# A change to a kernel

A Trainium2 kernel in raw Bass. Each change is traced through the code before it is run; then its result is given, and at the end why.

## The inputs

From the reference program:

~~~python
D_MODEL = 1024
BATCH = 1
SEQ = 256
DEPTH = 1
DEC_BATCH = 1
DEC_SEQ = 2048
PAST_LEN = 128
N_ATTN_HEADS = 4
QK_DIM = 64
V_DIM = 2 * QK_DIM
ATTN_WIDTH = N_ATTN_HEADS * V_DIM
QK_WIDTH = N_ATTN_HEADS * 2 * QK_DIM
N_FOURIER_GROUPS = 4
FOURIER_GROUP_DIM = 128
FOURIER_WIDTH = N_FOURIER_GROUPS * FOURIER_GROUP_DIM
MIX_WIDTH = ATTN_WIDTH + FOURIER_WIDTH
IN_WIDTH = 2 * QK_WIDTH + ATTN_WIDTH + FOURIER_WIDTH
D_FF = -(-8 * D_MODEL // (3 * 256)) * 256
ROPE_THETA = 10000.0
Q_BLOCK = 128
LN_EPS = 1e-5
ALPHA = (2 * DEPTH) ** 0.25
BETA = (8 * DEPTH) ** -0.25
N_MOD = 6
kernel_name = 'hymba_fnet_diffattn_deepnorm_encoder'
_drawn_inputs = setup_inputs
def setup_inputs(seed: int = 0) -> dict:
    key = jax.random.key(seed)
    ks = jax.random.split(key, 24)
    nrm = lambda k, shape, s: jax.random.normal(k, shape, jnp.float32) * s
    w_in = nrm(ks[4], (DEPTH, D_MODEL, IN_WIDTH), D_MODEL ** -0.5)
    v_scale = jnp.concatenate([jnp.ones((2 * QK_WIDTH,), jnp.float32),
                               jnp.full((ATTN_WIDTH,), BETA, jnp.float32),
                               jnp.ones((FOURIER_WIDTH,), jnp.float32)])
    w_in = w_in * v_scale
    return {
        'x_prompt': nrm(ks[0], (BATCH, SEQ, D_MODEL), 1.0),
        'x_sample': nrm(ks[1], (DEC_BATCH, DEC_SEQ, D_MODEL), 1.0),
        'c_prompt': nrm(ks[2], (BATCH, D_MODEL), 1.0),
        'c_sample': nrm(ks[3], (DEC_BATCH, D_MODEL), 1.0),
        'w_ada': nrm(ks[5], (DEPTH, D_MODEL, N_MOD * D_MODEL), 0.1 * D_MODEL ** -0.5),
        'b_ada': nrm(ks[6], (DEPTH, N_MOD * D_MODEL), 0.01),
        'w_in': w_in,
        'lambda_q1': nrm(ks[7], (DEPTH, QK_DIM), 0.1),
        'lambda_k1': nrm(ks[8], (DEPTH, QK_DIM), 0.1),
        'lambda_q2': nrm(ks[9], (DEPTH, QK_DIM), 0.1),
        'lambda_k2': nrm(ks[10], (DEPTH, QK_DIM), 0.1),
        'subln_g': 1.0 + nrm(ks[11], (DEPTH, V_DIM), 0.02),
        'w_fourier': nrm(ks[12], (DEPTH, N_FOURIER_GROUPS, FOURIER_GROUP_DIM, FOURIER_GROUP_DIM), FOURIER_GROUP_DIM ** -0.5),
        'w_out': nrm(ks[13], (DEPTH, MIX_WIDTH, D_MODEL), BETA * MIX_WIDTH ** -0.5),
        'ln1_g': 1.0 + nrm(ks[14], (DEPTH, D_MODEL), 0.02),
        'ln1_b': nrm(ks[15], (DEPTH, D_MODEL), 0.02),
        'w_gate': nrm(ks[16], (DEPTH, D_MODEL, D_FF), BETA * D_MODEL ** -0.5),
        'w_up': nrm(ks[17], (DEPTH, D_MODEL, D_FF), BETA * D_MODEL ** -0.5),
        'w_down': nrm(ks[18], (DEPTH, D_FF, D_MODEL), BETA * D_FF ** -0.5),
        'ln2_g': 1.0 + nrm(ks[19], (DEPTH, D_MODEL), 0.02),
        'ln2_b': nrm(ks[20], (DEPTH, D_MODEL), 0.02),
    }
def setup_inputs(seed=0):
    import zlib
    import numpy as np
    out = dict(_drawn_inputs(seed))
    spreads = {}
    factors = {'lambda_q1': 31.712,
     'lambda_k1': 49.64,
     'lambda_q2': 24.467,
     'lambda_k2': 38.392,
     'subln_g': 61.69,
     'ln1_g': 23.651,
     'ln1_b': 23.459,
     'ln2_g': 23.545,
     'ln2_b': 24.214,
     'w_gate': 4.852,
     'w_up': 4.733,
     'w_down': 4.731}
    for name, (base, spread) in spreads.items():
        noise = np.random.default_rng([zlib.crc32(name.encode()), seed]).standard_normal(out[name].shape)
        drawn = base * np.exp(spread * noise) if base else spread * noise
        out[name] = __import__('jax').numpy.asarray(drawn.astype(out[name].dtype))
    for name, factor in factors.items():
        out[name] = (out[name] * factor).astype(out[name].dtype)
    return out
~~~

## The kernel

This version passes the check below. Parts that the changes do not touch are left out, as marked.

~~~python
from contextlib import ExitStack
import concourse.bass as bass
from concourse import mybir
F32 = mybir.dt.float32
F32R = mybir.dt.float32r
ALU = mybir.AluOpType
ACT = mybir.ActivationFunctionType
AX_X = mybir.AxisListType.X
P = 128
D = 1024
KD = D // P
PROMPT, SAMPLE = 256, 2048
PT, ST = PROMPT // P, SAMPLE // P
NT = PT + ST
HEADS, QK, MAPS = 4, 64, 2
GROUPS = 4
WIDTH = 2048
MOD = 6 * D
FF = 2816
FT = FF // P
EPS = 1e-5
F32_MAX = 3.4028234663852886e38
ALPHA = 2 ** 0.25
LAMBDA_INIT = 0.8 - 0.6
BLOCK_TILES = 6
SH1, SC1, G1, SH2, SC2, G2 = range(6)
class Scope:
    def __init__(self, nc, ctx, tag):
        self.nc, self.ctx, self.tag = nc, ctx, tag
        self.sems = []
        ctx.callback(self.release)
    def sb(self, name, shape, dt=F32):
        return self.ctx.enter_context(self.nc.sbuf_tensor(f"{self.tag}_{name}", shape, dt))
    def ps(self, name, shape, dt=F32):
        return self.ctx.enter_context(self.nc.psum_tensor(f"{self.tag}_{name}", shape, dt))
    def sem(self, name):
        self.sems.append(self.nc.alloc_semaphore(f"{self.tag}_{name}"))
        return self.sems[-1]
    def release(self):
        if self.sems:
            self.nc.clear_and_free_semaphores(self.sems)
            self.nc.all_engine_barrier()
class Chain:
    def __init__(self, eng):
        self.eng = eng
    def step(self, ins):
        return ins
    def wait(self):
        self.eng.drain()
def over_tiles(eng, body, chains=(), per_tile=()):
    body(0, 0)
    body(1, 1)
    starts = [c.base + c.n for c in chains]
    with eng.Fori(0, (NT - 4) // 2) as j:
        for c, s, k in zip(chains, starts, per_tile):
            c.base, c.n = s + 2 * k * j, 0
        body(2 + 2 * j, 0)
        body(3 + 2 * j, 1)
        for c, k in zip(chains, per_tile):
            assert c.n == 2 * k, (c.n, k)
    for c, s, k in zip(chains, starts, per_tile):
        c.base, c.n = s + (NT - 4) * k, 0
    body(NT - 2, 0)
    body(NT - 1, 1)
def at(t, n):
    return not isinstance(t, int) or t >= n
def last(t):
    return isinstance(t, int) and t == NT - 1
# ... lines 69 to 92 stand in the diff
        RING, HALF, NCH = 4, MOD // 2, MOD // 2 // 512
        wa = s.sb("wa", [P, RING, HALF])
        c_in = s.sb("c_in", [P, KD, 2])
        c_silu = s.sb("c_silu", [P, KD, 2])
        bias = s.sb("bias", [2, MOD])
        rows = s.sb("rows", [2, MOD])
        lam_v = s.sb("lam_v", [1, 4, QK])
        lam_p = s.sb("lam_p", [1, 2, QK])
        lam_s = s.sb("lam_s", [1, 8])
        exp_work = s.sb("exp_work", [1, 4, 2])
        exp_bits = s.sb("exp_bits", [1, 2], mybir.dt.int32)
        acc = s.ps("acc", [2, NCH, 512])
        cols = s.ps("cols", [P, 32, 2])
        lamb = s.ps("lamb", [P, 512])
        in_landed, c_landed, silu_done = s.sem("in_landed"), s.sem("c_landed"), s.sem("silu_done")
        w_landed = [s.sem(f"w_landed{i}") for i in range(RING)]
        w_used, rows_done = s.sem("w_used"), s.sem("rows_done")
        cols_done = s.sem("cols_done")
        lam_diff, lamb_done, stored = s.sem("lam_diff"), s.sem("lamb_done"), s.sem("stored")
        dve_step, kept = s.sem("dve_step"), s.sem("kept")
        chunks = [(h, k) for h in range(2) for k in range(KD)]
        block = ctx.enter_context(nc.Block())
        @block.sync
        def _(sp):
            sp.dma_start(c_in[:], cT).then_inc(c_landed, 16)
            for i, (h, k) in enumerate(chunks):
                if i >= RING:
                    sp.wait_ge(w_used, i - RING + 1)
                sp.dma_start(wa[:, i % RING, :],
                             w_ada[k * P:(k + 1) * P, h * HALF:(h + 1) * HALF]).then_inc(w_landed[i % RING], 16)
                if i == 0:
                    for r in range(2):
                        sp.dma_start(bias[r:r + 1, :], b_ada).then_inc(in_landed, 16)
                    sp.dma_start(lam_v[:], lam_in).then_inc(in_landed, 16)
                    sp.dma_start(keep["ident"][:], keep["ident_in"]).then_inc(in_landed, 16)
                    sp.dma_start(keep["subln"][:], keep["subln_in"]).then_inc(in_landed, 16)
            sp.wait_ge(rows_done, 2 * NCH)
            sp.dma_start(mod_rows, rows[:]).then_inc(stored, 16)
            sp.wait_ge(stored, 16)
        @block.scalar
        def _(act):
            act.wait_ge(c_landed, 16)
            nc.scalar.activation(c_silu[:], c_in[:], ACT.Silu).then_inc(silu_done, 1)
        @block.tensor
        def _(pe):
            pe.wait_ge(silu_done, 1)
            for i, (h, k) in enumerate(chunks):
                pe.wait_ge(w_landed[i % RING], 16 * (i // RING + 1))
                if k == 0 and h:
                    pe.wait_ge(rows_done, NCH * h)
                for n in range(NCH):
                    m = nc.tensor.matmul(acc[:, n, :], c_silu[:, k, :], wa[:, i % RING, n * 512:(n + 1) * 512],
                                         start=(k == 0), stop=(k == KD - 1))
                m.then_inc(w_used, 1)
            pe.wait_ge(in_landed, 16 * 5)
            pe.wait_ge(lam_diff, 1)
            pe.wait_ge(kept, 1)
            nc.tensor.matmul(lamb[:, 0:1], keep["ones"][0:1, :], lam_s[:, 5:6], start=True, stop=True).then_inc(lamb_done, 1)
            pe.wait_ge(rows_done, 2 * NCH)
            for n in range(32):
                part = (SH1, SC1, SH2, SC2)[n // KD] * D + (n % KD) * P
                m = nc.tensor.transpose(cols[:, n, :], rows[:, part:part + P], keep["ident"][0:2, 0:2])
            m.then_inc(cols_done, 1)
        @block.vector
        def _(dve):
            chain = Chain(dve)
# ... lines 159 to 163 left out
            nc.vector.tensor_reduce(lam_s[:, 0:2], lam_p[:], AX_X, ALU.add)
            chain.wait()
            exponential(nc, dve, lam_s[:, 2:4], lam_s[:, 0:2], exp_work, exp_bits[:])
            chain.step(nc.vector.tensor_tensor(lam_s[:, 4:5], lam_s[:, 3:4], lam_s[:, 2:3], ALU.subtract))
            chain.wait()
            nc.vector.tensor_scalar(lam_s[:, 5:6], lam_s[:, 4:5], -LAMBDA_INIT, None, ALU.add).then_inc(lam_diff, 1)
            for h in range(2):
                dve.wait_ge(w_used, KD * (h + 1))
                for n in range(NCH):
                    col = slice(h * HALF + n * 512, h * HALF + (n + 1) * 512)
                    nc.vector.tensor_tensor(rows[:, col], acc[:, n, :], bias[:, col], ALU.add).then_inc(rows_done, 1)
# ... lines 175 to 185 left out
            for n in range(4):
                add = 1.0 if n % 2 else 0.0
                nc.vector.tensor_scalar(keep["mod"][:, n * KD:(n + 1) * KD, :], cols[:, n * KD:(n + 1) * KD, :],
                                        add, None, ALU.add)
def project(nc, keep, x, w_in, rope, q_d, k_d, v_d, u_d):
    with ExitStack() as ctx:
# ... lines 192 to 198 left out
        h_hi = s.sb("h_hi", [P, 2, KD, P], F32R)
        h_lo = s.sb("h_lo", [P, 2, KD, P], F32R)
# ... lines 201 to 216 left out
        hhi_done, hlo_done = s.sem("hhi_done"), s.sem("hlo_done")
# ... lines 218 to 268 left out
        def _(act):
            def split_h(t, slot):
                act.wait_ge(h_done, t + 1)
                if at(t, 2):
                    act.wait_ge(chunk_done[3], t - 1)
                nc.scalar.activation(h_hi[:, slot, :, :], h_raw[:], ACT.Copy).then_inc(hhi_done, 1)
# ... lines 275 to 279 left out
            split_h(0, 0)
# ... lines 281 to 283 left out
            def body(t, slot):
                if not last(t):
                    split_h(t + 1, 1 - slot)
# ... lines 287 to 295 left out
        def _(pool):
# ... lines 297 to 299 left out
            def split_l(t, slot):
                pool.wait_ge(hhi_done, t + 1)
                if at(t, 2):
                    pool.wait_ge(chunk_done[3], t - 1)
                nc.gpsimd.tensor_tensor(h_lo[:, slot, :, :], h_raw[:], h_hi[:, slot, :, :].bitcast(F32),
                                        ALU.subtract).then_inc(hlo_done, 1)
            rstd(0, 0)
            split_l(0, 0)
            def body(t, slot):
# ... lines 309 to 313 left out
                for c in (0, 1):
                    pool.wait_ge(turned_done, 2 * t + c + 1)
                    nc.gpsimd.tensor_tensor(out[:, 0, c * 512:(c + 1) * 512], turned[:, c, 0, :], turned[:, c, 1, :],
                                            ALU.add).then_inc(qk_out, 1)
            over_tiles(pool, body)
        @block.tensor
        def _(pe):
# ... lines 321 to 327 left out
            def products(c, k, slot):
                cols = slice(c * 512, (c + 1) * 512)
                nc.tensor.matmul(acc[:, c, :], h_hi[:, slot, k, :], w_hi[:, k, cols], start=(k == 0), stop=False)
                nc.tensor.matmul(acc[:, c, :], h_hi[:, slot, k, :], w_lo[:, k, cols], start=False, stop=False)
                return nc.tensor.matmul(acc[:, c, :], h_lo[:, slot, k, :], w_hi[:, k, cols], start=False,
# ... lines 333 to 341 left out
            def body(t, slot):
                if not last(t):
                    transposes(t + 1, 1 - slot)
                pe.wait_ge(hlo_done, t + 1)
# ... lines 346 to 366 left out
        def _(dve):
            chain = Chain(dve)
            def norm(t, slot):
# ... lines 370 to 377 left out
                nc.vector.tensor_scalar(mv[:, slot, 2:3], mv[:, slot, 1:2], EPS, None, ALU.add).then_inc(var_done, 1)
                dve.wait_ge(rstd_done, t + 1)
                nc.vector.tensor_scalar(x_n[:, slot, :], x_in[:, slot, :], mv[:, slot, 0:1], mv[:, slot, 3:4],
                                        ALU.subtract, ALU.mult).then_inc(xn_done, 1)
# ... lines 382 to 384 left out
            def modulate(t, slot):
                g = 0 if isinstance(t, int) and t < PT else 1
                dve.wait_ge(tp_done, t + 1)
                if at(t, 1):
                    dve.wait_ge(hlo_done, t)
                for k in range(KD):
                    ins = nc.vector.tensor_scalar(h_raw[:, k, :], tp[:, k, :], keep["mod"][:, KD + k, g:g + 1],
                                                  keep["mod"][:, k, g:g + 1], ALU.mult, ALU.add)
# ... lines 393 to 395 left out
            for k in range(KD):
                dve.wait_ge(w_hi_done, k + 1)
                nc.vector.tensor_tensor(w_lo[:, k, :], w_raw[:, k % 2, :], w_hi[:, k, :].bitcast(F32),
                                        ALU.subtract).then_inc(w_lo_done, 1)
# ... lines 400 to 460 left out
def attention_sample(nc, keep, q_d, k_d, v_d, att_d):
    with ExitStack() as ctx:
# ... lines 463 to 699 left out
        def _(pool):
            def split_q(m, slot):
                pool.drain()
                pool.wait_ge(qhi_done, m + 1)
                for form in range(2):
                    rows = slice(QK - form * QK, 2 * QK - form * QK)
                    m_ = nc.gpsimd.tensor_tensor(q_t[rows, slot, form, :, :], q_raw[rows, slot, :, :],
                                                 q_t[rows, slot, form, :, :].bitcast(F32), ALU.subtract)
                m_.then_inc(qsplit_done, 1)
                pool.drain()
            split_q(0, 0)
            split_q(1, 1)
            def split_w(st, i):
# ... lines 713 to 715 left out
                nc.gpsimd.tensor_tensor(w_lo[:, t.c // 2, 4 * i:4 * i + 4, cols], w_raw[:],
                                        w_hi[:, t.c // 2, 4 * i:4 * i + 4, cols].bitcast(F32),
                                        ALU.subtract).then_inc(odd_lo_done, 1)
            def step(st):
# ... lines 720 to 722 left out
                if weighing(st):
# ... lines 724 to 727 left out
                    pool.drain()
                    nc.gpsimd.tensor_tensor(e[:, b, 0, HALF:], e[:, b, 0, HALF:], e[:, b, 1, HALF:], ALU.add).then_inc(w2_done, 1)
# ... lines 730 to 737 left out
                if live and st.n in (1, 3):
# ... lines 739 to 741 left out
                    nc.gpsimd.tensor_tensor(v_lo[:, kts, :], v_raw[:, kts, :], v_hi[:, kts, :].bitcast(F32),
                                            ALU.subtract).then_inc(vlo_done, 1)
# ... lines 744 to 746 left out
        def _(dve):
            nc.vector.memset(halves[:], -0.5).then_inc(ready, 1)
            def highest(st, mp):
# ... lines 750 to 754 left out
                dve.drain()
                nc.vector.tensor_scalar(peak[:, mp, 2:3], peak[:, mp, 0:1], peak[:, mp, 1:2], -(QK ** -0.5),
                                        ALU.max, ALU.mult).then_inc(peak_done, 1)
            def split_k(st, i):
                dve.wait_ge(khi_done, 4 * st.head + i + 1)
                cols = slice(i % 2 * HALF, (i % 2 + 1) * HALF)
                nc.vector.tensor_tensor(k_t[QK:, i // 2, cols], k_raw[QK:, i // 2, cols], k_t[QK:, i // 2, cols].bitcast(F32),
                                        ALU.subtract).then_inc(klo_done, 1)
            def split_w(st, i):
# ... lines 764 to 766 left out
                nc.vector.tensor_tensor(w_lo[:, t.c // 2, 4 * i:4 * i + 4, cols], ring[:, 0, :, :],
                                        w_hi[:, t.c // 2, 4 * i:4 * i + 4, cols].bitcast(F32),
                                        ALU.subtract).then_inc(ring_read[0], 1)
            def step(st):
# ... lines 771 to 781 left out
                if weighing(st):
# ... lines 783 to 785 left out
                    nc.vector.tensor_tensor(total[:, t.c, :], sums[:, r, 0, :], sums[:, r, 1, :], ALU.add)
                    dve.drain()
                    nc.vector.reciprocal(ratio[:, 2:3], total[:, t.c, 1:2])
                    dve.drain()
# ... lines 790 to 802 left out
                if weighing(st):
                    dve.drain()
                    nc.vector.scalar_tensor_tensor(e[:, t.c, 0, 0:HALF], e[:, t.c, 1, 0:HALF], ratio[:, r:r + 1],
                                                   e[:, t.c, 0, 0:HALF], ALU.mult, ALU.add).then_inc(w_done, 1)
                if turning(st):
                    split_w(st, 2)
                if st.odd and 5 <= (st.N if st.known else 5):
                    p, slot = st.half - 2, (st.c - 5) // 2 % 2
                    if not live:
                        dve.drain()
# ... lines 813 to 816 left out
                    nc.vector.scalar_tensor_tensor(var[:, 0, :], o[:, slot, 2 * P:2 * P + 2], 1.0 / P, var[:, 1, :],
                                                   ALU.mult, ALU.add)
                    dve.drain()
                    nc.vector.tensor_scalar(var[:, 2, :], var[:, 0, :], 1e-30, None, ALU.max).then_inc(var_done, 1)
                if not st.odd and 4 <= (st.N if st.known else 4) and not (st.known and st.N > LAST + 2):
# ... lines 822 to 824 left out
                    dve.drain()
# ... lines 826 to 836 left out
def attention_prompt(nc, keep, q_d, k_d, v_d, att_d):
    with ExitStack() as ctx:
# ... lines 839 to 941 left out
        def _(dve):
            nc.vector.memset(halves[:], -0.5)
            dve.wait_ge(hi_done, 1)
            nc.vector.tensor_tensor(k_t[QK:], k_raw[QK:], k_t[QK:].bitcast(F32), ALU.subtract).then_inc(lo_done, 1)
            dve.wait_ge(hi_done, 2)
            nc.vector.tensor_tensor(q_t[QK:, 0], q_raw[QK:], q_t[QK:, 0].bitcast(F32), ALU.subtract)
            nc.vector.tensor_tensor(q_t[:QK, 1], q_raw[:QK], q_t[:QK, 1].bitcast(F32), ALU.subtract).then_inc(lo_done, 1)
            dve.wait_ge(hi_done, 3)
            nc.vector.tensor_tensor(v_lo[:], v_raw[:], v_hi[:].bitcast(F32), ALU.subtract).then_inc(lo_done, 1)
# ... lines 951 to 953 left out
            dve.drain()
# ... lines 955 to 958 left out
            dve.drain()
# ... lines 960 to 963 left out
            dve.drain()
            for u in range(U):
                nc.vector.scalar_tensor_tensor(e[:, u, 0, :], e[:, u, 1, :], ratio[:, 1, u:u + 1], e[:, u, 0, :],
                                               ALU.mult, ALU.add).then_inc(w_done, 1)
            for h in range(HEADS):
                dve.wait_ge(whi_done, h + 1)
                nc.vector.tensor_tensor(w_lo[:, h, :, :].rearrange("p t q -> p (t q)"), bank[:, h, :],
                                        w_hi[:, h, :, :].rearrange("p t q -> p (t q)").bitcast(F32), ALU.subtract).then_inc(wlo_done, 1)
# ... lines 972 to 975 left out
            nc.vector.scalar_tensor_tensor(var[:, 2, :], bank[:, 0, 0:U], 1.0 / P, var[:, 1, :], ALU.mult, ALU.add)
            dve.drain()
# ... lines 978 to 987 left out
def fourier_sample(nc, keep, u_d, w_f, chan, tab_s, four_d):
    with ExitStack() as ctx:
        s = Scope(nc, ctx, "fou")
        HT = ST // 2
# ... lines 992 to 1018 left out
        steps = [(par, tr, k) for par in range(2) for tr in range(2) for k in range(HT)]
        block = ctx.enter_context(nc.Block())
        @block.sync
        def _(sp):
# ... lines 1023 to 1030 left out
            for i, (par, tr, k) in enumerate(steps):
# ... lines 1032 to 1041 left out
        def _(pe):
# ... lines 1043 to 1047 left out
            for i, (par, tr, k) in enumerate(steps):
# ... lines 1049 to 1082 left out
        def _(act):
# ... lines 1084 to 1092 left out
            for i, (par, tr, k) in enumerate(steps):
# ... lines 1094 to 1097 left out
                if i + 1 < len(steps):
# ... lines 1099 to 1110 left out
        def _(dve):
            dve.wait_ge(chan_done, 1)
            for tr in range(2):
                dve.wait_ge(chi_done, tr + 1)
                nc.vector.tensor_tensor(chan_lo[:, tr, :], bank[:, tr, :], chan_hi[:, tr, :].bitcast(F32),
                                        ALU.subtract).then_inc(clo_done, 1)
            def split_tab(i):
                dve.wait_ge(thi_done, i + 1)
                nc.vector.tensor_tensor(tab_lo[:, i % 2, :], tab_raw[:, i % 2, :], tab_hi[:, i % 2, :].bitcast(F32),
                                        ALU.subtract).then_inc(tlo_done, 1)
            split_tab(0)
            for i, (par, tr, k) in enumerate(steps):
                if tr == 0:
                    if par == 0:
                        dve.wait_ge(u_landed[k], 32)
                        nc.vector.tensor_tensor(fold[:, k, :], u_raw[:, k, :], u_raw[:, k + HT, :], ALU.add).then_inc(fold_done, 1)
                    else:
                        nc.vector.tensor_tensor(u_raw[:, k, :], u_raw[:, k, :], u_raw[:, k + HT, :],
                                                ALU.subtract).then_inc(fold_done, 1)
                    src = fold if par == 0 else u_raw
                    dve.wait_ge(fhi_done, par * HT + k + 1)
                    nc.vector.tensor_tensor(fold_lo[:, par, k, :], src[:, k, :], fold_hi[:, par, k, :].bitcast(F32),
                                            ALU.subtract).then_inc(flo_done, 1)
                if i + 1 < len(steps):
                    split_tab(i + 1)
                if k == HT - 1:
                    for g in range(GROUPS):
                        dve.wait_ge(shi_done, 8 * par + 4 * tr + g + 1)
                        nc.vector.tensor_tensor(sum_lo[:, tr, g, :], bank[:, 4 * tr + g, :],
                                                sum_hi[:, tr, g, :].bitcast(F32), ALU.subtract).then_inc(slo_done, 1)
                    if tr == 1:
                        for g in range(GROUPS):
# ... lines 1143 to 1147 left out
                            if par == 0:
                                nc.vector.tensor_copy(out[:, 0:1], d[:, 0:1])
                                nc.vector.tensor_tensor(out[:, 2:SAMPLE // 2:2], d[:, 1:H], mirror[:, 1:H], ALU.subtract)
                                nc.vector.tensor_tensor(out[:, SAMPLE - 2:SAMPLE // 2:-2], d[:, 1:H], mirror[:, 1:H],
                                                        ALU.add).then_inc(combined, 1)
                            else:
                                nc.vector.tensor_tensor(out[:, 1:SAMPLE // 2:2], d, mirror, ALU.subtract)
                                nc.vector.tensor_tensor(out[:, SAMPLE - 1:SAMPLE // 2:-2], d, mirror,
                                                        ALU.add).then_inc(combined, 1)
# ... lines 1157 to 1159 left out
def fourier_prompt(nc, keep, u_d, w_f, chan, tab_p, four_d):
    with ExitStack() as ctx:
# ... lines 1162 to 1228 left out
        def _(dve):
            for n, (lo, raw, hi) in enumerate(((u_lo, u_raw, u_hi), (tab_lo, tab_raw, tab_hi))):
                dve.wait_ge(hi_done, n + 1)
                nc.vector.tensor_tensor(lo[:], raw[:], hi[:].bitcast(F32), ALU.subtract).then_inc(lo_done, 1)
            dve.wait_ge(hi_done, 3)
            nc.vector.tensor_tensor(chan_lo[:], bank[:, 0:2, :], chan_hi[:].bitcast(F32), ALU.subtract).then_inc(lo_done, 1)
            for g in range(GROUPS):
                dve.wait_ge(shi_done, g + 1)
                nc.vector.tensor_tensor(sum_lo[:, g, :], bank[:, 4 + g, :], sum_hi[:, g, :].bitcast(F32),
                                        ALU.subtract).then_inc(slo_done, 1)
# ... lines 1239 to 1253 left out
def mix_out(nc, keep, x, att_d, four_d, w_out, mod_rows, ln_g, ln_b, x1_d, h2_d):
    with ExitStack() as ctx:
# ... lines 1256 to 1354 left out
        def _(pool):
            def split(t, slot):
# ... lines 1357 to 1359 left out
                nc.gpsimd.tensor_tensor(m_lo[:, slot, :, :], m_raw[:, slot, :, :], m_hi[:, slot, :, :].bitcast(F32),
                                        ALU.subtract).then_inc(mlo_done, 1)
            split(0, 0)
            def step(t, slot, pair):
# ... lines 1364 to 1373 left out
                if within(t, 0):
# ... lines 1375 to 1381 left out
                    pool.drain()
                    nc.gpsimd.tensor_tensor(x1[:, slot, :], x1[:, slot, :], norm_b[:], ALU.add).then_inc(x1_done, 1)
# ... lines 1384 to 1412 left out
        def _(dve):
            for k in range(KD):
                dve.wait_ge(w_hi_done, k + 1)
                nc.vector.tensor_tensor(w_lo[:, k, :], w_raw[:, k % 2, :], w_hi[:, k, :].bitcast(F32),
                                        ALU.subtract).then_inc(w_lo_done, 1)
            dve.wait_ge(row_landed, 64)
            nc.vector.tensor_scalar(gate[:], gate[:], 1.0, None, ALU.add)
            dve.drain()
            def variance(stage, slot, src, done):
                for i in range(2):
                    nc.vector.bn_stats(stats[:, stage, i, :], src[:, slot, i * 512:(i + 1) * 512])
                dve.drain()
                nc.vector.bn_aggr(mv[:, stage, slot, 0:2], stats[:, stage, :, :])
                dve.drain()
                nc.vector.tensor_scalar(mv[:, stage, slot, 2:3], mv[:, stage, slot, 1:2], EPS, None, ALU.add).then_inc(done, 1)
            def normalise(stage, slot, dst, src):
                return nc.vector.tensor_scalar(dst[:, slot, :], src[:, slot, :], mv[:, stage, slot, 0:1],
                                               mv[:, stage, slot, 3:4], ALU.subtract, ALU.mult)
            def step(t, slot, pair):
                here = within(t, 0)
                before = within(back(t, 1), 0)
                if here:
# ... lines 1435 to 1440 left out
                    dve.drain()
                    dve.wait_ge(x_landed[slot], 16 * (pair + 1))
                    nc.vector.scalar_tensor_tensor(res[:, slot, :], x_in[:, slot, :], ALPHA, res[:, slot, :],
                                                   ALU.mult, ALU.add).then_inc(summed, 1)
                    dve.drain()
# ... lines 1446 to 1458 left out
def ffn(nc, keep, h2_d, x1_d, w_gu, w_dn, mod_rows, ln_g, ln_b, y):
    with ExitStack() as ctx:
        s = Scope(nc, ctx, "ffn")
        BLOCKS, TILES, PARTS = NT // BLOCK_TILES, BLOCK_TILES, FT // 2
        HALF = TILES * P // 2
        BANKS = 2 * TILES
# ... lines 1465 to 1467 left out
        h_in = s.sb("h_in", [P, 2, KD, P])
        h_hi = s.sb("h_hi", [P, KD, TILES * P], F32R)
        h_lo = s.sb("h_lo", [P, KD, TILES * P], F32R)
        sil = s.sb("sil", [P, 2, HALF])
        a_raw = s.sb("a_raw", [P, 2, HALF])
        a_hi = s.sb("a_hi", [P, 2, TILES * P], F32R)
        a_lo = s.sb("a_lo", [P, 2, TILES * P], F32R)
        total = s.sb("total", [P, TILES, D])
# ... lines 1476 to 1487 left out
        hhi_done, hlo_done, row_landed = s.sem("hhi_done"), s.sem("hlo_done"), s.sem("row_landed")
# ... lines 1489 to 1500 left out
        def parts(eng, step):
            for b in range(BLOCKS):
                step(b, 0, PARTS * b)
                with eng.Fori(1, PARTS - 1) as part:
                    step(b, part, PARTS * b + part)
                step(b, PARTS - 1, PARTS * (b + 1) - 1)
        def is_part(part, n):
            return isinstance(part, int) and part == n
        def is_last(b, part):
            return b == BLOCKS - 1 and is_part(part, PARTS - 1)
# ... lines 1511 to 1513 left out
        def _(sp):
            def weights(part, i):
                src = w_dn[part] if i == 2 else w_gu.rearrange("(t i) p c -> t i p c", i=2)[part][i]
# ... lines 1517 to 1519 left out
            def hidden(T):
                if T >= 2:
                    sp.wait_ge(hlo_done, T - 1)
                sp.dma_start(h_in[:, T % 2, :, :], h2_d[T].rearrange("p (k q) -> p k q", k=KD)).then_inc(h_landed[T % 2], 16)
            def residual(T):
                if T >= 4:
                    sp.wait_ge(y_stored[T % 4], 16 * (T // 4))
                sp.dma_start(out[:, T % 4, :], x1_d[T]).then_inc(x1_landed[T % 4], 16)
            def finish(b):
                for T in range(TILES * b, TILES * (b + 1)):
                    sp.wait_ge(y_done, T + 1)
                    sp.dma_start(y[T], out[:, T % 4, :]).then_inc(y_stored[T % 4], 16)
                    if T + 4 < TILES * (b + 1):
                        residual(T + 4)
# ... lines 1534 to 1537 left out
            for T in range(2, TILES):
# ... lines 1539 to 1544 left out
            def step(b, part, G):
                if b < BLOCKS - 1 and is_part(part, PARTS - 1):
                    hidden(TILES * (b + 1))
                    hidden(TILES * (b + 1) + 1)
                if is_part(part, PARTS - 1):
                    for T in range(TILES * b, TILES * b + 4):
                        residual(T)
                if not is_last(b, part):
                    for i in range(3):
                        sp.wait_ge(wlo_done[i], G + 1)
                        weights(0 if is_part(part, PARTS - 1) else part + 1, i)
                if b and is_part(part, 0):
                    finish(b - 1)
                if is_part(part, PARTS - 1) and b < BLOCKS - 1:
                    for T in range(TILES * (b + 1) + 2, TILES * (b + 2)):
                        hidden(T)
            parts(sp, step)
            finish(BLOCKS - 1)
# ... lines 1563 to 1565 left out
        def _(act):
# ... lines 1567 to 1574 left out
            def split_h(b):
                for j in range(TILES):
                    T = TILES * b + j
                    act.wait_ge(h_landed[T % 2], 16 * (T // 2 + 1))
                    if b and j == 0:
                        act.wait_ge(u_done[1], 2 * PARTS * b)
                    nc.scalar.activation(h_hi[:, :, j * P:(j + 1) * P], h_in[:, T % 2, :, :], ACT.Copy).then_inc(hhi_done, 1)
# ... lines 1582 to 1586 left out
            split_w(0, 0)
            split_h(0)
            split_w(1, 0)
            def step(b, part, G):
                split_w(2, G)
                for i in range(2):
                    U = 2 * G + i
                    for c in range(2):
                        act.wait_ge(g_done[c], U + 1)
                        if i or begun(G):
                            act.wait_ge(prod_done[c], U)
                        nc.scalar.activation(sil[:, c, :], gu[:, c, 0, 0:HALF], ACT.Silu).then_inc(silu_done[c], 1)
                        if b and is_part(part, 0) and 2 * i + c < 3:
                            for j in range(2):
                                normalise(TILES * (b - 1) + 2 * (2 * i + c) + j)
                        act.wait_ge(prod_done[c], U + 1)
                        if i == 0 and c == 0 and begun(G):
                            act.wait_ge(dn_done, BANKS * G)
                        nc.scalar.activation(a_hi[:, i, c * HALF:(c + 1) * HALF], a_raw[:, c, :], ACT.Copy).then_inc(ahi_done[c], 1)
                    if not is_last(b, part):
                        split_w(i, G + 1)
                if is_part(part, PARTS - 1) and b < BLOCKS - 1:
                    split_h(b + 1)
            parts(act, step)
            for T in range(NT - TILES, NT):
                normalise(T)
        @block.gpsimd
        def _(pool):
            def split_w(i, G):
                pool.wait_ge(whi_done[i], G + 1)
                nc.gpsimd.tensor_tensor(w_lo[:, i, :], w_raw[:, i, :], w_hi[:, i, :].bitcast(F32), ALU.subtract).then_inc(wlo_done[i], 1)
            def rstd(T):
                slot = T % 4
                pool.wait_ge(var_done, T + 1)
                nc.gpsimd.tensor_tensor(mv[:, slot, 3:4], mv[:, slot, 2:3], keep["minus_half"][:], ALU.pow)
                pool.drain()
                nc.gpsimd.tensor_tensor(mv[:, slot, 5:6], mv[:, slot, 4:5], mv[:, slot, 3:4], ALU.mult).then_inc(rstd_done, 1)
            def scale(T):
                pool.wait_ge(normed, T + 1)
                nc.gpsimd.tensor_tensor(out[:, T % 4, :], out[:, T % 4, :], norm_g[:], ALU.mult).then_inc(scaled, 1)
            split_w(0, 0)
            split_w(1, 0)
            pool.wait_ge(row_landed, 64)
            def step(b, part, G):
                tail = TILES * (b - 1) if b and is_part(part, 0) else None
                if tail is None:
                    split_w(2, G)
                for n in range(4):
                    i, c = n // 2, n % 2
                    if tail is not None and n < 3:
                        rstd(tail + 2 * n)
                        rstd(tail + 2 * n + 1)
                        scale(tail + 2 * n)
                    pool.wait_ge(ahi_done[c], 2 * G + i + 1)
                    tokens = slice(c * HALF, (c + 1) * HALF)
                    nc.gpsimd.tensor_tensor(a_lo[:, i, tokens], a_raw[:, c, :], a_hi[:, i, tokens].bitcast(F32),
                                            ALU.subtract).then_inc(alo_done[c], 1)
                    if tail is not None:
                        if n < 3:
                            scale(tail + 2 * n + 1)
                        if n == 0:
                            split_w(2, G)
                        if n == 2:
                            split_w(0, G + 1)
                        if n == 3:
# ... lines 1652 to 1657 stand in the diff
                if T + 1 < NT:
                    rstd(T + 1)
                scale(T)
        @block.tensor
        def _(pe):
            def step(b, part, G):
                for i in range(2):
                    U = 2 * G + i
                    pe.wait_ge(wlo_done[i], G + 1)
                    for c in range(2):
                        if is_part(part, 0) and i == 0:
                            pe.wait_ge(hlo_done, TILES * b + TILES // 2 * (c + 1))
                        if i or begun(G):
                            pe.wait_ge(prod_done[c], U)
                        tokens = slice(c * HALF, (c + 1) * HALF)
                        for which, done in ((0, g_done), (1, u_done)):
                            dst = gu[:, c, which, 0:HALF]
                            for k in range(KD):
                                cols = slice((which * KD + k) * P, (which * KD + k + 1) * P)
                                nc.tensor.matmul(dst, w_hi[:, i, cols], h_hi[:, k, tokens], start=(k == 0), stop=False)
                                nc.tensor.matmul(dst, w_hi[:, i, cols], h_lo[:, k, tokens], start=False, stop=False)
                                m = nc.tensor.matmul(dst, w_lo[:, i, cols], h_hi[:, k, tokens], start=False, stop=(k == KD - 1))
                            m.then_inc(done[c], 1)
                pe.wait_ge(wlo_done[2], G + 1)
                for m_ in range(BANKS):
                    if m_ == 0:
                        pe.wait_ge(alo_done[0], 2 * G + 2)
                    if m_ == BANKS // 2:
                        pe.wait_ge(alo_done[1], 2 * G + 2)
                    if m_ >= 4 or begun(G):
                        pe.wait_ge(added, BANKS * G + m_ - 3)
                    dst = dn[:, m_ % 4, :]
                    tokens = slice(m_ // 2 * P, (m_ // 2 + 1) * P)
                    for i in range(2):
                        cols = slice(i * D + m_ % 2 * 512, i * D + (m_ % 2 + 1) * 512)
                        nc.tensor.matmul(dst, a_hi[:, i, tokens], w_hi[:, 2, cols], start=(i == 0), stop=False)
                        nc.tensor.matmul(dst, a_hi[:, i, tokens], w_lo[:, 2, cols], start=False, stop=False)
                        m = nc.tensor.matmul(dst, a_lo[:, i, tokens], w_hi[:, 2, cols], start=False, stop=(i == 1))
                    m.then_inc(dn_done, 1)
# ... lines 1697 to 1707 stand in the diff
                dve.drain()
                dve.wait_ge(x1_landed[slot], 16 * (T // 4 + 1))
                nc.vector.scalar_tensor_tensor(out[:, slot, :], out[:, slot, :], ALPHA, tile, ALU.mult, ALU.add)
                dve.drain()
                for i in range(2):
                    nc.vector.bn_stats(stats[:, i, :], out[:, slot, i * 512:(i + 1) * 512])
                dve.drain()
                nc.vector.bn_aggr(mv[:, slot, 0:2], stats[:])
                dve.drain()
                nc.vector.tensor_scalar(mv[:, slot, 4:5], mv[:, slot, 0:1], -1.0, None, ALU.mult)
                nc.vector.tensor_scalar(mv[:, slot, 2:3], mv[:, slot, 1:2], EPS, None, ALU.add).then_inc(var_done, 1)
# ... lines 1719 to 1734 stand in the diff
                    dve.wait_ge(silu_done[c], 2 * G + i + 1)
                    if i or begun(G):
                        dve.wait_ge(alo_done[c], 2 * G + i)
                    nc.vector.tensor_tensor(a_raw[:, c, :], sil[:, c, :], gu[:, c, 1, 0:HALF], ALU.mult).then_inc(prod_done[c], 1)
                    if tail is not None and n < 3:
                        for j in (2 * n, 2 * n + 1):
                            if j + 2 < TILES:
                                residual(tail + j + 2)
                            shift(tail + j)
                dve.drain()
                for m in range(BANKS):
                    dve.wait_ge(dn_done, BANKS * G + m + 1)
                    dst = total[:, m // 2, m % 2 * 512:(m % 2 + 1) * 512]
                    if is_part(part, 0):
# ... lines 1749 to 1756 stand in the diff
                        if m // 2 >= 2:
                            shift(TILES * b + m // 2 - 2)
            parts(dve, step)
            shift(NT - 2)
            shift(NT - 1)
def layer(nc, debug, a):
    def scratch(name, shape):
        kind = "ExternalOutput" if debug else "Internal"
        return nc.dram_tensor(name, shape, F32, kind=kind).ap()
    tiles = HEADS * NT
    mod_rows = scratch("scr_mod_rows", [2, MOD])
    q_d, k_d = (scratch("scr_" + n, [tiles // 2, P, 2 * P]) for n in ("q_d", "k_d"))
    v_d = scratch("scr_v_d", [tiles, P, P])
    u_d = scratch("scr_u_d", [NT, P, 512])
    att_d = scratch("scr_att_d", [tiles // 2, P, 2 * P])
    four_d = scratch("scr_four_d", [GROUPS, P, NT * P])
    x1_d = scratch("scr_x1_d", [NT, P, D])
    h2_d = scratch("scr_h2_d", [NT, P, KD * P])
    with ExitStack() as ctx:
        s = Scope(nc, ctx, "keep")
        keep = {
            "ident": s.sb("ident", [P, P]), "ones": s.sb("ones", [P, P]), "minus_half": s.sb("minus_half", [P, 1]),
            "mod": s.sb("mod", [P, 32, 2]), "neg_lam": s.sb("neg_lam", [P, 4]), "lam_scale": s.sb("lam_scale", [P, 1]),
            "subln": s.sb("subln", [P, 1]), "subln_g": s.sb("subln_g", [P, 1]),
            "ident_in": a["ident"], "subln_in": a["subln_g"],
        }
        modulation(nc, keep, a["cT"], a["w_ada"], a["b_ada"], mod_rows, a["lam"])
        project(nc, keep, a["x"], a["w_in"], a["rope"], q_d, k_d, v_d, u_d)
        attention_sample(nc, keep, q_d, k_d, v_d, att_d)
        attention_prompt(nc, keep, q_d, k_d, v_d, att_d)
        fourier_sample(nc, keep, u_d, a["w_f"], a["chan"], a["tab_s"], four_d)
        fourier_prompt(nc, keep, u_d, a["w_f"], a["chan"], a["tab_p"], four_d)
        mix_out(nc, keep, a["x"], att_d, four_d, a["w_out"], mod_rows, a["ln1_g"], a["ln1_b"], x1_d, h2_d)
        ffn(nc, keep, h2_d, x1_d, a["w_gu"], a["w_dn"], mod_rows, a["ln2_g"], a["ln2_b"], a["y"])
def constants():
    import numpy as np
    inv = np.float32(10000.0) ** (-np.arange(0, QK, 2, dtype=np.float32) / np.float32(QK))
    rope = np.zeros((NT, P, 2, QK), np.float32)
    for first, n in ((0, PT), (PT, ST)):
        ang = np.arange(n * P, dtype=np.float32)[:, None] * inv[None, :]
        c, s = np.cos(ang), np.sin(ang)
        rope[first:first + n, :, 0] = np.concatenate([c, c], 1).reshape(n, P, QK)
        rope[first:first + n, :, 1] = np.concatenate([-s, s], 1).reshape(n, P, QK)
    n = np.arange(SAMPLE // 2)
    tab_s = np.zeros((2, 2, SAMPLE // 2, SAMPLE // 4), np.float32)
    for par in range(2):
        turn = 2 * np.pi * (np.outer(n, 2 * np.arange(SAMPLE // 4) + par) % SAMPLE) / SAMPLE
        tab_s[par, 0], tab_s[par, 1] = np.cos(turn) / (SAMPLE * P) ** 0.5, np.sin(turn) / (SAMPLE * P) ** 0.5
    tab_s[0, 1, :, 0] = (1 - 2 * (n % 2)) / (SAMPLE * P) ** 0.5
    m = np.arange(PROMPT)
    turn = 2 * np.pi * (np.outer(m, m) % PROMPT) / PROMPT
    tab_p = np.concatenate([np.cos(turn), -np.sin(turn)], 1).astype(np.float32) / np.float32((PROMPT * P) ** 0.5)
    c = np.arange(P)
    turn = 2 * np.pi * (np.outer(c, c) % P) / P
    chan = np.stack([np.cos(turn), np.sin(turn)]).astype(np.float32)
    return {"rope": rope, "ident": np.eye(P, dtype=np.float32), "chan": chan,
            "tab_s": tab_s.reshape(2, 2, ST // 2, P, SAMPLE // 4), "tab_p": tab_p.reshape(PT, P, 2 * PROMPT)}
DEBUG = True
def kernel(**inputs):
    import numpy as np
    import concourse.bacc as bacc
    from concourse.bass_utils import run_bass_kernel_spmd
    i = {k: np.asarray(v) for k, v in inputs.items()}
    arrays = {
        "x": np.concatenate([i["x_prompt"][0], i["x_sample"][0]]).reshape(NT, P, D),
# ... lines 1822 to 1840 left out
~~~

## The check

Each version is built for the chip and then run in the instruction-level simulator with its race detector on. The run must end, and the outputs must be finite and agree with the reference within bounds. A version can fail by a data race, a semaphore race, a deadlock, NaN or inf, wrong values, a read of memory that it has not written, or a refusal by the build. The simulator fills memory that was never written with NaN and refuses most reads of bytes that still belong to an earlier tile.

## Change 1, to the kernel above

~~~diff
--- before.py
+++ after.py
@@ -69,24 +69,24 @@
 def exponential(nc, dve, out, x, work, bits):
     clamped, n, r, q = (work[:, i, :] for i in range(4))
     nearest = 1.5 * 2 ** 23
-    def chained(*steps):
-        for one in steps:
-            one()
-            dve.drain()
     v = nc.vector
-    chained(
-        lambda: v.tensor_scalar(clamped, x, -87.0, 89.0, ALU.max, ALU.min),
-        lambda: v.tensor_scalar(q, clamped, 1.4426950408889634, nearest, ALU.mult, ALU.add),
-        lambda: v.tensor_scalar(n, q, -nearest, None, ALU.add),
-        lambda: v.scalar_tensor_tensor(r, n, -0.693359375, clamped, ALU.mult, ALU.add),
-        lambda: v.scalar_tensor_tensor(clamped, n, 2.12194440e-4, r, ALU.mult, ALU.add),
-        lambda: v.tensor_scalar(q, clamped, 1.9875691500e-4, None, ALU.mult))
+    v.tensor_scalar(clamped, x, -87.0, 89.0, ALU.max, ALU.min)
+    dve.drain()
+    v.tensor_scalar(q, clamped, 1.4426950408889634, nearest, ALU.mult, ALU.add)
+    dve.drain()
+    v.tensor_scalar(n, q, -nearest, None, ALU.add)
+    dve.drain()
+    v.scalar_tensor_tensor(q, n, -0.693359375, clamped, ALU.mult, ALU.add)
+    dve.drain()
+    v.scalar_tensor_tensor(r, n, 2.12194440e-4, q, ALU.mult, ALU.add)
+    v.tensor_scalar(bits, n, 127.0, 2.0 ** 23, ALU.add, ALU.mult)
+    dve.drain()
+    v.tensor_scalar(q, r, 1.9875691500e-4, None, ALU.mult)
+    dve.drain()
     for c in (1.3981999507e-3, 8.3334519073e-3, 4.1665795894e-2, 1.6666665459e-1, 5.0000001201e-1, 1.0):
-        v.scalar_tensor_tensor(q, q, c, clamped, ALU.add, ALU.mult)
+        v.scalar_tensor_tensor(q, q, c, r, ALU.add, ALU.mult)
         dve.drain()
-    chained(
-        lambda: v.tensor_scalar(bits, n, 127.0, 2.0 ** 23, ALU.add, ALU.mult),
-        lambda: v.scalar_tensor_tensor(out, q, 1.0, bits.bitcast(F32), ALU.add, ALU.mult))
+    v.scalar_tensor_tensor(out, q, 1.0, bits.bitcast(F32), ALU.add, ALU.mult)
 def modulation(nc, keep, cT, w_ada, b_ada, mod_rows, lam_in):
     with ExitStack() as ctx:
         s = Scope(nc, ctx, "mod")
@@ -1652,6 +1652,13 @@
                             split_w(1, G + 1)
                     elif c and not is_last(b, part):
                         split_w(i, G + 1)
+                if is_part(part, PARTS - 1) and b < BLOCKS - 1:
+                    for j in range(TILES):
+                        T = TILES * (b + 1) + j
+                        pool.wait_ge(hhi_done, T + 1)
+                        nc.gpsimd.tensor_tensor(h_lo[:, :, j * P:(j + 1) * P], h_in[:, T % 2, :, :],
+                                                h_hi[:, :, j * P:(j + 1) * P].bitcast(F32),
+                                                ALU.subtract).then_inc(hlo_done, 1)
             parts(pool, step)
             rstd(NT - TILES)
             for T in range(NT - TILES, NT):
@@ -1697,11 +1704,6 @@
             parts(pe, step)
         @block.vector
         def _(dve):
-            def split_h(T):
-                dve.wait_ge(hhi_done, T + 1)
-                j = T % TILES
-                nc.vector.tensor_tensor(h_lo[:, :, j * P:(j + 1) * P], h_in[:, T % 2, :, :],
-                                        h_hi[:, :, j * P:(j + 1) * P].bitcast(F32), ALU.subtract).then_inc(hlo_done, 1)
             def residual(T):
                 slot, tile = T % 4, total[:, T % TILES, :]
                 nc.vector.tensor_tensor(tile, tile, gate2[:, 0 if T < PT else 1, :], ALU.mult)
@@ -1719,16 +1721,14 @@
             def shift(T):
                 dve.wait_ge(scaled, T + 1)
                 nc.vector.tensor_tensor(out[:, T % 4, :], out[:, T % 4, :], norm_b[:], ALU.add).then_inc(y_done, 1)
-            for T in range(TILES):
-                split_h(T)
+            for j in range(TILES):
+                dve.wait_ge(hhi_done, j + 1)
+                nc.vector.tensor_tensor(h_lo[:, :, j * P:(j + 1) * P], h_in[:, j % 2, :, :],
+                                        h_hi[:, :, j * P:(j + 1) * P].bitcast(F32), ALU.subtract).then_inc(hlo_done, 1)
             dve.wait_ge(row_landed, 64)
             nc.vector.tensor_scalar(gate2[:], gate2[:], 1.0, None, ALU.add)
             def step(b, part, G):
                 tail = TILES * (b - 1) if b and is_part(part, 0) else None
-                if tail is not None:
-                    dve.drain()
-                    residual(tail)
-                    residual(tail + 1)
                 for n in range(4):
                     i, c = n // 2, n % 2
                     dve.wait_ge(u_done[c], 2 * G + i + 1)
@@ -1749,8 +1749,9 @@
                         nc.vector.tensor_copy(dst, dn[:, m % 4, :]).then_inc(added, 1)
                     else:
                         nc.vector.tensor_tensor(dst, dst, dn[:, m % 4, :], ALU.add).then_inc(added, 1)
-                    if m % 2 and is_part(part, PARTS - 1) and b < BLOCKS - 1:
-                        split_h(TILES * (b + 1) + m // 2)
+                    if m in (3, 7) and is_part(part, PARTS - 1) and b < BLOCKS - 1:
+                        dve.drain()
+                        residual(TILES * b + m // 4)
                     if m % 2 and is_last(b, part):
                         dve.drain()
                         residual(TILES * b + m // 2)
~~~

### Trace

1. The hunks, in order.
- `exponential`: `chained` is unrolled; `r` and `q` take new roles, `bits` is written earlier, and the drain after the final write of `out` is gone. Touches `exp_work`, `exp_bits`, `lam_s[:, 2:4]`.
- GpSimd `step`: at the last part of blocks 0 and 1, six `h_lo` splits are added. Touches `h_in`, `h_hi`, `h_lo`, `hhi_done`, `hlo_done`.
- VectorE: `split_h` is deleted; block 0's splits are inlined with the same indices.
- VectorE `step`: the drain and `residual(tail)`, `residual(tail + 1)` at part 0 are removed.
- VectorE bank loop: `split_h` is replaced by a drain and `residual(TILES * b + m // 4)` at `m` 3 and 7. Touches `total`, `out`, `stats`, `mv`, `x1_landed`, `var_done`.

2. Values in `exponential`. `q` first holds the rounding sum, and `n` is taken from it after a drain. Then `q = n*(-0.693359375) + clamped`, drain, `r = n*2.12194440e-4 + q`. This `r` equals the old second value of `clamped`, and the polynomial now multiplies by `r`. `bits` reads only `n`, written two drains earlier, so it is independent of its neighbour that writes `r`. The overwrite `q = r*1.9875691500e-4` follows a drain that covers both the read of `q` and the write of `r`. The arithmetic is unchanged.

3. The end of `exponential`. The old last `chained` drained after each step, including the write of `out`. The new function ends on `v.scalar_tensor_tensor(out, q, 1.0, bits.bitcast(F32), ALU.add, ALU.mult)` with no drain and no increment. The caller is printed without a gap:
`exponential(nc, dve, lam_s[:, 2:4], lam_s[:, 0:2], exp_work, exp_bits[:])`
`chain.step(nc.vector.tensor_tensor(lam_s[:, 4:5], lam_s[:, 3:4], lam_s[:, 2:3], ALU.subtract))`
Does `chain.step` order the two? `Chain.step` only does `return ins`. The drain lives in `chain.wait()`, which comes after the subtract. So the subtract reads columns 2 and 3 of `lam_s`, exactly the two elements the preceding VectorE instruction writes, with nothing between them.

4. Is program order on VectorE enough? The Trainium skill, "VectorE: DVE Perf Modes", warns that the per-op pipeline flush is not a data-visibility fence: with no semaphore between two consecutive VectorE ops, a reader of what the previous op just wrote saw stale data on trn2. Both instructions are on partition 0 with SBUF operands, so no change of quadrant holds the second one. This is an unordered read-after-write on `lam_s[:, 2:4]`, issued on every run, in `modulation`, the first phase of `layer`.

5. GpSimd splits, legality. `h_in`, `h_hi` and `h_lo` are all `s.sb` tensors, so no PSUM operand reaches GpSimd. Shapes are `[P, 8, 128]` on all three operands. The output is F32R from F32 inputs, elementwise on the same partitions, so no core reads another core's partitions.

6. GpSimd splits, counts. `TILES` = 6, `BLOCKS` = 3, `PARTS` = 11, `BANKS` = 12. VectorE takes `hlo_done` to 6 for T = 0..5; GpSimd adds T = 6..11 at G = 10 and T = 12..17 at G = 21, total 18. Can the two producers be confused? GpSimd's first split waits `hhi_done >= 7`. That increment comes from ScalarE's `split_h(1)`, after `act.wait_ge(u_done[1], 22)`, and those matmuls sit behind `pe.wait_ge(hlo_done, 6)` at G = 0. All six VectorE increments therefore precede the seventh. TensorE's waits at b = 1 are 9 and 12, at b = 2 they are 15 and 18, each matched by GpSimd's sequence.

7. Overwrite of `h_lo`. TensorE reads `h_lo` in the gate and up matmuls; the last of block 0 increments `u_done[1]` to 22. ScalarE waits for that value before the j = 0 copy, and GpSimd waits on that copy through `hhi_done`. The write follows the last read. The reload of `h_in` is held by `sp.wait_ge(hlo_done, T - 1)`: `hidden(8)` waits 7, the split of T = 6 in slot 0.

8. A cycle through the sync queue? At G = 10 the order is `hidden(6)`, `hidden(7)`, `residual(0..3)`, three weight loads behind `wlo_done[i] >= 11`, then `hidden(8..11)`. GpSimd posts `wlo_done[2]` = 11 at the start of step G = 10 and the other two in step 9, all before its splits. ScalarE's `split_h(1)` for T = 8 needs `h_landed`, which needs `hlo_done` 7, which needs only T = 6. GpSimd's `split_w(i, 11)` precedes the splits and needs weights that the sync queue issues before `hidden(8)`. The chain advances.

9. Moved residuals, data. Bank `m` adds into `total[:, m // 2, ...]`. At m = 3, `residual(6b + 0)` reads tile 0, finished at m = 1; at m = 7, `7 // 4` = 1 reads tile 1, finished at m = 3. The new `dve.drain()` precedes each. Later adds touch tiles 2 to 5 only. At part 0 of the next block, tiles 0 and 1 are overwritten after the `dve.drain()` ahead of the bank loop. `var_done` still rises in order: T = 0, 1 at G = 10, T = 2..5 at G = 11.

10. Moved residuals, waits. `residual(0)` waits `x1_landed[0] >= 16`, loaded at G = 10 ahead of the weight waits. For b = 1, T = 6 uses slot 2 and waits `16 * (6 // 4 + 1)` = 32. The load waits `y_stored[2] >= 16`, issued in `finish(0)` at G = 11, ten parts earlier. Slot 2 of `mv` was last read for T = 2, whose `shift(2)` ran on VectorE at G = 11 behind `scaled`, downstream of `rstd(2)`. The body of `normalise` is left out, so its link to `normed` is not traced here.

11. The removed drain at part 0. `residual(tail + 2)` at n = 0 reads `total` tile 2, added at m = 5 of the previous step; the drain at m = 7 covers it. `residual(tail + 3)` reads tile 3, added at m = 7 just before that same drain. Tiles 4 and 5 are read at n = 1, after the drains inside residuals 2 and 3. The last op of a residual reads `mv`, and the next one writes another slot after several drains. These reads stay ordered.

12. Weighing. The `ffn` changes keep their counts, slots and orderings wherever the printed lines decide them, and no buffer grows. The one fault found is in step 3: the final write of `exponential` to `lam_s[:, 2:4]` and the subtract that reads it are adjacent VectorE instructions with the drain between them removed. It is present on every schedule and is met in the first phase, before any of the `ffn` code runs. The version is expected to be stopped by the race detector for a data race on `lam_s`.

Verdict before the run: it fails with a data race (chance of passing: 5 in 100).

### Result

The version failed with a data race.

~~~text
RaceCondition: Single-core race (core 0)
READ(mod_lam_s) without proper synchronization with prior op WRITE(mod_lam_s) which is DVE instruction #18, but this READ is only synchronized with DVE instructions through #17.
Prior Instruction I-280 : DVE TensorScalarPtr out=[dt.float32@mod_lam_s_set+2:[[8, 1], [1, 2]]] in=[dt.float32@mod_exp_work_set+6:[[8, 1], [1, 2]], 1, dt.float32@mod_exp_bits_set:[[2, 1], [1, 2]]] op0=AluOpType.add reverse0=False op1=AluOpType.mult reverse1=False apply_transpose=False is_tensor_scalar_addr=False is_scalar_tensor_tensor=True is_tensor_tensor_scan=False negate_second_output=False 
Current Instruction I-281 : DVE TensorTensor out=[dt.float32@mod_lam_s_set+4:[[8, 1], [1, 1]]] in=[dt.float32@mod_lam_s_set+3:[[8, 1], [1, 1]], dt.float32@mod_lam_s_set+2:[[8, 1], [1, 1]]] op=AluOpType.subtract 
~~~

## Trying a fix

Step 3 already found it: I-280, DVE instruction #18, is the last write of `exponential`, to `mod_lam_s` elements 2 and 3; I-281 is the caller's subtract, ordered only through #17. A drain between them is owed, best at the end of `exponential`, where its `out` is finished.

~~~diff
--- before.py
+++ after.py
@@ -88,4 +88,5 @@
         dve.drain()
     v.scalar_tensor_tensor(out, q, 1.0, bits.bitcast(F32), ALU.add, ALU.mult)
+    dve.drain()
 def modulation(nc, keep, cT, w_ada, b_ada, mod_rows, lam_in):
     with ExitStack() as ctx:
~~~

The drain completes the write of `lam_s[:, 2:4]` before the subtract reads it; the later `chain.wait()` still covers `lam_s[:, 4:5]`. No count or buffer changes. The risk is a second fault that this early stop hid, in the GpSimd splits or the moved residuals of `ffn`. Their counts, slots and drains recount cleanly in the printed lines, with the left-out body of `normalise` the main unknown, so a pass is likely. Chance of passing: 91 in 100.

The patched version passed the check.

The run confirms that the one missing drain was the fault and that the moved `ffn` work passes the simulator with it; the patched version was not run on a chip. The patch cures the fault: it completes the write before the subtract reads it. It adds no more order than needed here, since the subtract is the next VectorE instruction. Of the change, only the removal of that final drain is taken back. The `ffn` hunks were not tested one by one.

## Why change 1 failed

The deciding rule is that program order on VectorE does not order a read after a write; the Trainium skill, "VectorE: DVE Perf Modes", states it. Before the change, the final drain of `chained` protected the same two instructions.

A chip is exposed too: that page measured stale reads on trn2 between consecutive VectorE ops with no semaphore, and a stale `lam_s` would feed the `lamb` matmul. This pair on a chip: not run.

The trace in hindsight. The forecast of the failure was right. Steps 3 and 4 decided it and hold. Step 4's remark that no instruction is held applies the skill's model and was not run. Step 10 left `normalise` untraced because its body is left out, and step 8 relied on ScalarE's `split_w` and the tail of `weights`, also left out. The patched version differs from the failing one only by the drain, so the `ffn` changes of steps 5 to 11 clear the simulator's check; that settles nothing about the chip. The trace named no second fault, and none showed.

To carry over. When a helper that drained after every VectorE step is unrolled by hand, check whether the caller reads or overwrites what its last step wrote before the next drain or semaphore wait that covers that step. Open wrappers such as `chain.step` to see whether they order anything at all.
